# A change to a kernel

A Trainium2 kernel in Tile. Each change is traced through the code before it is run; then its result is given, and at the end why.

## The inputs

From the reference program:

~~~python
D_MODEL = 2048
BATCH = 1
SEQ = 256
DEPTH = 1
N_MIXERS = 3
EPS = 1e-6
GLA_HEADS = 4
GLA_DK = D_MODEL // 2
GLA_DV = D_MODEL
GLA_HK = GLA_DK // GLA_HEADS
GLA_HV = GLA_DV // GLA_HEADS
GLA_RANK = 16
GLA_TAU = 16.0
GLA_CHUNK = 64
GLA_IN = 2 * GLA_DK + 2 * GLA_DV + GLA_RANK
POOL_WINDOWS = (2, 4, 8, 16)
POOL_GROUPS = 4
POOL_GW = D_MODEL // POOL_GROUPS
DIFF_HEADS = 8
DIFF_HD = D_MODEL // DIFF_HEADS // 2
DIFF_VD = 2 * DIFF_HD
Q_BLOCK = 128
REL_BUCKETS = 32
REL_MAX_DIST = 128
FFN_HIDDEN = ((8 * D_MODEL + 3 * 256 - 1) // (3 * 256)) * 256
N_GLA = (DEPTH + 2) // N_MIXERS
N_POOL = (DEPTH + 1) // N_MIXERS
N_DIFF = DEPTH // N_MIXERS
D_HEAD = 128
NSA_HEADS = 8
NSA_KV_GROUPS = 2
NSA_Q_PER_KV = NSA_HEADS // NSA_KV_GROUPS
SB_HEADS = 8
MIX_WIDTH = (NSA_HEADS + SB_HEADS) * D_HEAD
NSA_KV_WIDTH = NSA_KV_GROUPS * D_HEAD
IN_WIDTHS = (NSA_HEADS * D_HEAD,) + (NSA_KV_WIDTH,) * 6 + (NSA_HEADS * 3,) + (SB_HEADS * D_HEAD,) * 3
IN_COLS = sum(IN_WIDTHS)
def setup_inputs(seed=0):
    out = dict(first_inputs(seed))
    for name, value in second_inputs(seed + 1).items():
        if name != "x":
            out[name + "_2"] = value
    return out
def setup_inputs(seed=0):
    import zlib
    import numpy as np
    out = dict(_drawn_inputs(seed))
    spreads = {}
    factors = {'gla_b_a': 3.096,
     'gla_g_norm': 5.999,
     't5_table_2': 3.016,
     'norm_mix_2': 5.576,
     'cmp_pos_k_2': 8.0,
     'cmp_pos_v_2': 8.0,
     'norm_mem_q_2': 8.0,
     'norm_mem_kv_2': 8.0,
     'norm_ffn_2': 58.432,
     'norm_final_2': 7.708}
    for name, (base, spread) in spreads.items():
        noise = np.random.default_rng([zlib.crc32(name.encode()), seed]).standard_normal(out[name].shape)
        drawn = base * np.exp(spread * noise) if base else spread * noise
        out[name] = __import__('jax').numpy.asarray(drawn.astype(out[name].dtype))
    for name, factor in factors.items():
        out[name] = (out[name] * factor).astype(out[name].dtype)
    return out
~~~

## The kernel

This version passes the check below. Parts that the changes do not touch are left out, as marked.

~~~python
import math
from contextlib import ExitStack
import numpy as np
import concourse.bass as bass
import concourse.tile as tile
from concourse import mybir
F32 = mybir.dt.float32
F32R = mybir.dt.float32r
U32 = mybir.dt.uint32
U8 = mybir.dt.uint8
AF = mybir.ActivationFunctionType
ALU = mybir.AluOpType
PSUM = bass.MemoryType.PSUM
DRAM = bass.MemoryType.DRAM
P = 128
T = 256
D = 2048
KT = D // P
EPS = 1e-6
FF = 5632
FCH = 4
FJ = FF // P // FCH
NEG = -1e30
LEVELS = (64, 32, 16, 8, 4, 2, 1)
N_SPILL = 56
LAG = 4
PER = 3
def weight_order(a):
    r = []
    def add(srcs, w=2048, pool=0):
        for n, s in enumerate(srcs):
            r.append((s, w, bool(pool) and n % pool == pool - 1))
    def rows(t, lo, hi):
        return [t[n] for n in range(lo, hi)]
    add([a["w_alr"]], KT * 16)
    add(rows(a["w_qk"], 0, 16))
    for h in range(4):
        add([a["w_v"][h, g] for g in range(4)])
    add(rows(a["w_r"], 0, 16))
    add(rows(a["w_go"], 0, 16))
    for c in range(FCH):
        add(rows(a["w_gu"], 2 * FJ * c, 2 * FJ * (c + 1)))
        add([a["w_dn"][c, n] for n in range(16)], FJ * P)
    add(rows(a["w_in2"], 0, 16))
    for c in range(2):
        add([a["w_in2v"][c, g] for g in range(4)])
    add(rows(a["w_in2"], 24, 32))
    add([a["w_in2v"][2, g] for g in range(4)])
    add([a["w_gate"]], KT * 24)
    add(rows(a["w_in2"], 16, 24))
    add(rows(a["w_mk"], 0, 4))
    add(rows(a["w_out2"], 0, 16))
    add(rows(a["w_mq"], 0, 4))
    add([a["w_mv"][g] for g in range(4)])
    add(rows(a["w_mo"], 0, 4))
    add(rows(a["w_pq"], 0, 16), pool=2)
    add(rows(a["peer_u"], 0, N_SPILL), pool=4)
    n = N_SPILL // 4
    for c in range(32 - n):
        add(rows(a["peer_u"], 4 * (n + c), 4 * (n + c) + 4))
        if c < n:
            add([a["peer_v"][c, d] for d in range(4)])
        add([a["peer_v"][n + c, d] for d in range(4)])
    for c in range(32 - n, n):
        add([a["peer_v"][c, d] for d in range(4)])
    return r
def build(tc, a, out, dbg=None):
# ... lines 68 to 70 left out
    with es:
        cp = es.enter_context(tc.tile_pool(name="consts", bufs=1))
        wp = es.enter_context(tc.tile_pool(name="weights", bufs=1))
        pl = es.enter_context(tc.tile_pool(name="ps_lin", bufs=4, space=PSUM))
        pa = es.enter_context(tc.tile_pool(name="ps_att", bufs=4, space=PSUM))
        dp = es.enter_context(tc.tile_pool(name="scratch", bufs=1, space=DRAM))
        last_pe = [None]
        def pin(ins):
            if last_pe[0] is not None:
                tc.add_manual_dep(ins.ins, last_pe[0], mybir.DependencyInfo(
                    mybir.DependencyClass.NoSync, mybir.DependencyReason.DATA), reason="order")
            last_pe[0] = ins.ins.name
        def mm(ps, l, r, start=True, stop=True, **kw):
            pin(nc.tensor.matmul(ps, l, r, start=start, stop=stop, **kw))
        def transpose(ps, src):
            pin(nc.tensor.transpose(ps, src, ident[:src.shape[0], :src.shape[0]]))
        def mm3(ps, lh, ll, rh, rl, start, stop):
            mm(ps, lh, rh, start, False)
            mm(ps, lh, rl, False, False)
            mm(ps, ll, rh, False, stop)
        fillers = []
        def pump(n=1):
            while n > 0 and fillers:
                try:
                    next(fillers[0])
                    n -= 1
                except StopIteration:
                    fillers.pop(0)
        def together(*gens):
            gens = list(gens)
            while gens:
                for g in list(gens):
                    try:
                        next(g)
                    except StopIteration:
                        gens.remove(g)
                yield
        def drain():
            while fillers:
                pump()
        def ctile(name, shape, dt=F32, src=None):
            t = cp.tile(list(shape), dt, name=name, tag=name)
            if src is not None:
                nc.sync.dma_start(t, src)
            return t
        x = ctile("x", [P, KT, T])
        gains = ctile("gains", [P, 7, KT], src=a["gains"])
        xh = ctile("xh", [P, KT, T], F32R)
        xl = ctile("xl", [P, KT, T], F32R)
# ... lines 120 to 122 left out
        ones = ctile("ones", [P, P])
# ... lines 124 to 128 left out
        rstd = ctile("rstd", [P, T])
        rcol = ctile("rcol", [P, 2])
        acc = ctile("acc", [P, 2, T])
        def split(h, l, src, eng=None):
            nc.scalar.activation(h, src, AF.Copy)
            (eng or nc.vector).tensor_tensor(l, src, h.bitcast(F32), ALU.subtract)
        order = weight_order(a)
        st = dict(next=0, ext=None, nr=2, nw=2, held=[])
        raw_free, w_free, ready = [0, 1], [0, 1], []
        def buffers(pool, nr=2, nw=2):
            st.update(ext=pool, nr=nr, nw=nw)
            for free, n in ((raw_free, nr), (w_free, nw)):
                free[:] = [i for i in free if i < n]
            for free, n, busy in ((raw_free, nr, []), (w_free, nw, [r[3] for r in ready] + st["held"])):
                free += [i for i in range(n) if i not in free and i not in busy]
        def wtile(tag, i, dt=F32):
            pool = wp if i < 2 else st["ext"]
            return pool.tile([P, 2048], dt, name=tag, tag=f"{tag}{i}", bufs=1)
        def raw_tile():
            i = raw_free.pop(0)
            raw_free.append(i)
            return wtile("wr", i)
        def load_ahead(most=99):
            while w_free and st["next"] < len(order) and most > 0:
                most -= 1
                src, w, pool = order[st["next"]]
                st["next"] += 1
                raw = raw_tile()
                nc.sync.dma_start(raw[:, :w], src)
                i = w_free.pop(0)
                h, l = wtile("wh", i, F32R), wtile("wl", i, F32R)
                split(h[:, :w], l[:, :w], raw[:, :w], nc.gpsimd if pool else None)
                ready.append((w, h, l, i))
        def weight(kt, n, hold=False):
            if not hold:
                w_free.extend(i for i in st["held"] if i < st["nw"])
                st["held"] = []
            load_ahead()
            w, h, l, i = ready.pop(0)
            st["held"].append(i)
            assert w == kt * n, (w, kt, n)
            v = lambda t: t[:, :w].rearrange("p (k n) -> p k n", n=n)
            return v(h), v(l)
        def lin(pairs, ah, al, evac, kt=KT, late=(), hook=None, rate=0):
            for j in range(pairs):
                ps = pl.tile([P, 2, T], F32, name="lin", tag="lin")
                if j == 0 and late:
                    ws = [weight(kt, P), weight(kt, P, hold=True)]
                    early = [k for k in range(kt) if k not in late]
                    for ks_ in (early, late):
                        for i, (wh, wl) in enumerate(ws):
                            for k in ks_:
                                first, end = i == 0 and k == early[0], k == late[-1]
                                mm(ps[:, i], wh[:, k], ah[:, k], first, False, skip_group_check=True)
                                mm(ps[:, i], wh[:, k], al[:, k], False, False, skip_group_check=True)
                                mm(ps[:, i], wl[:, k], ah[:, k], False, end, skip_group_check=True)
                else:
                    for i in range(2):
                        wh, wl = weight(kt, P)
                        for k in range(kt):
                            mm3(ps[:, i], wh[:, k], wl[:, k], ah[:, k], al[:, k], k == 0, k == kt - 1)
                        if i == 0:
                            pump(rate)
                if hook and j == 0:
                    hook()
                evac(j, ps)
                pump(rate)
        def lin_tok(ah, al, evac, rate=0):
            ps = [pl.tile([P, 512], F32, name="lin", tag="lin") for _ in range(2)]
# ... lines 198 to 209 left out
        def att():
            return pa.tile([P, 512], F32, name="att", tag="att")
        def feed(gi, j, src=None, h=None, l=None):
            src = x[:, 2 * j:2 * j + 2] if src is None else src
            h, l = (xh, xl) if h is None else (h, l)
            for i in range(2):
                k = 2 * j + i
                g = gains[:, gi, k:k + 1]
                nc.scalar.activation(h[:, k], src[:, i], AF.Copy, scale=g)
                nc.vector.scalar_tensor_tensor(l[:, k], src[:, i], g, h[:, k].bitcast(F32), ALU.mult, ALU.subtract)
            square(j, src)
        def square(j, src):
            if j == 0:
                nc.scalar.activation(acc, src, AF.Square)
            else:
                sq = cp.tile([P, 2, T], F32, name="sq", tag="sq", bufs=2)
                nc.scalar.activation(sq, src, AF.Square)
                nc.gpsimd.tensor_tensor(acc, acc, sq, ALU.add)
        def root(dst, ps, scale=1.0):
            t = cp.tile([P, T], F32, name="rt", tag="rt")[:, :ps.shape[1]]
            nc.scalar.activation(t, ps, AF.Sqrt, bias=eps, scale=scale)
            nc.vector.reciprocal(dst, t)
        def rms(cols=None, dst=None):
            ps = att()
            for i in range(2):
                mm(ps[:, :T], ones, acc[:, i], i == 0, i == 1)
            root(rstd if dst is None else dst, ps[:, :T])
            if cols is not None:
                ps = att()
                for tt in range(2):
                    for i in range(2):
                        mm(ps[:, tt:tt + 1], acc[:, i, tt * P:tt * P + P], ones[:, 0:1], i == 0, i == 1)
                root(cols, ps[:, 0:2])
        def rstd_b(n):
            return rstd[:, None, :].to_broadcast([P, n, T])
        def residual(gi=None):
            def evac(j, ps):
                xs = x[:, 2 * j:2 * j + 2]
                nc.vector.tensor_tensor(xs, ps, xs, ALU.add)
                if gi is not None:
                    feed(gi, j)
            return evac
        def show(name, t):
            if name in dbg:
                nc.sync.dma_start(dbg[name], t)
        with ExitStack() as e1:
            g0 = e1.enter_context(tc.tile_pool(name="gla0", bufs=1))
# ... lines 257 to 265 left out
            S0 = g0.tile([P, 4, T], F32, name="S0")
            S1 = g0.tile([P, 4, P], F32, name="S1")
            R = g0.tile([P, KT, T], F32, name="R")
            V, O, RH = {}, {}, {}
            def vtile():
                return g0.tile([P, 2, 512], F32, name="V", tag="V", bufs=5)
            with ExitStack() as e2:
                g1 = e2.enter_context(tc.tile_pool(name="gla1", bufs=1))
                masks = g1.tile([P, 8, P], U8, name="masks")
                E = lambda: g1.tile([P, 8, T], F32, name="E", tag="lv", bufs=2)
# ... lines 276 to 278 left out
                reset = g1.tile([P, T], F32, name="reset")
# ... lines 280 to 283 left out
                qT = g1.tile([P, 8, T], F32, name="qT")
                kT = g1.tile([P, 8, T], F32, name="kT")
                bT = g1.tile([P, 8, T], F32, name="bT")
                alr = g1.tile([16, T], F32, name="alr")
                ps = pl.tile([P, 2, T], F32, name="lin", tag="lin")
# ... lines 289 to 292 left out
                def first():
                    rms(cols=rcol)
                    nc.vector.tensor_tensor(alr, alr_ps[:16, 0], rstd[:16], ALU.mult)
                def decay():
                    z, y = bT, E()
                    for j in range(4):
                        ps = pa.tile([P, 2, T], F32, name="att", tag="att")
# ... lines 300 to 312 left out
                def scores(hf, lt, rt, mask):
                    sl = slice(hf * P, hf * P + P)
                    ps = pa.tile([P, 4, P], F32, name="att", tag="att")
                    for h in range(4):
                        for i in range(2):
                            mm(ps[:, h], lt[:, 2 * h + i, sl], rt[:, 2 * h + i, sl], i == 0, i == 1)
                    dst = S0[:, :, 0:P] if hf == 0 else S1[:, :, :]
                    mb = mask[:, None, :].to_broadcast([P, 4, P])
                    if lt is kT:
                        nc.vector.tensor_tensor(dst, ps, mb, ALU.mult)
                    else:
                        nc.vector.copy_predicated(dst, mb, ps)
                def level(hh):
                    W = E()
# ... lines 327 to 339 left out
                def level_halves():
                    b64 = bT.rearrange("p d (c j) -> p d c j", j=64)
                    W = E()
                    w64 = W.rearrange("p d (c j) -> p d c j", j=64)
                    last = b64[:, :, :, 63]
                    l01 = g1.tile([P, 8, 1], F32, name="l01")
# ... lines 346 to 356 left out
                def score_steps():
                    W = level_halves()
# ... lines 359 to 363 left out
                    ps = pa.tile([P, 4, P], F32, name="att", tag="att")
# ... lines 365 to 369 left out
                    for li in range(len(LEVELS)):
                        W = nxt
# ... lines 372 to 376 left out
                def out_steps():
                    for h in range(4):
                        o = O[h] = vtile().rearrange("p a (b t) -> p (a b) t", t=T)
                        osq = cp.tile([P, 2, T], F32, name="sq", tag="sq", bufs=2)
                        for j in range(2):
                            ps = pa.tile([P, 2, T], F32, name="att", tag="att")
# ... lines 383 to 389 left out
                            else:
                                s = cp.tile([P, 2, T], F32, name="sq", tag="sq", bufs=2)
# ... lines 392 to 397 left out
                        rh = RH[h] = g0.tile([P, T], F32, name="rh", tag="rh", bufs=2)
# ... lines 399 to 401 left out
                def evac_q(j, ps):
                    nc.vector.scalar_tensor_tensor(qT[:, 2 * j:2 * j + 2], ps, 1.0 / 16.0, rstd_b(2), ALU.mult, ALU.mult)
                def evac_k(j, ps):
                    nc.vector.tensor_tensor(kT[:, 2 * j:2 * j + 2], ps, rstd_b(2), ALU.mult)
# ... lines 406 to 413 left out
                    def evac_v(tt, ps, v=V[h]):
                        nc.vector.tensor_scalar(v[:, tt], ps, rcol[:, tt:tt + 1], None, ALU.mult)
                    lin_tok(xh, xl, evac_v, rate=1)
                rt = [0]
                def evac_r(j, ps):
                    t = R[:, 2 * j:2 * j + 2]
                    nc.vector.tensor_tensor(t, ps, rstd_b(2), ALU.mult)
                    nc.scalar.activation(t, t, AF.Silu)
# ... lines 422 to 425 left out
            g2 = e1.enter_context(tc.tile_pool(name="gla2", bufs=1))
            yh = g2.tile([P, KT, T], F32R, name="yh")
            yl = g2.tile([P, KT, T], F32R, name="yl")
            done = [0]
            def ready_pairs():
                while done[0] // 2 in RH and rt[0] > done[0]:
                    j = done[0]
                    y = g2.tile([P, 2, T], F32, name="y", tag="y", bufs=2)
                    for i in range(2):
                        k = 2 * j + i
                        nc.vector.scalar_tensor_tensor(y[:, i], R[:, k], g_norm[:, k % 4:k % 4 + 1],
                                                       O[j // 2][:, k % 4], ALU.mult, ALU.mult)
                    split(yh[:, 2 * j:2 * j + 2], yl[:, 2 * j:2 * j + 2], y)
                    done[0] += 1
# ... lines 440 to 450 left out
        with ExitStack() as e1:
            fp = e1.enter_context(tc.tile_pool(name="ffn", bufs=2))
            buffers(fp, 3, 3)
            for c in range(FCH):
                hh_ = fp.tile([P, FJ, T], F32R, name="hh", tag="hh")
                hl_ = fp.tile([P, FJ, T], F32R, name="hl", tag="hl")
                def evac_gu(j, ps):
                    gu = fp.tile([P, 2, T], F32, name="gu", tag="gu")
                    nc.vector.tensor_tensor(gu, ps, rstd_b(2), ALU.mult)
                    sg = fp.tile([P, T], F32, name="sg", tag="sg")
                    nc.scalar.activation(sg, gu[:, 0], AF.Silu)
                    hv = fp.tile([P, T], F32, name="hv", tag="hv")
                    nc.gpsimd.tensor_tensor(hv, sg, gu[:, 1], ALU.mult)
                    split(hh_[:, j], hl_[:, j], hv)
# ... lines 465 to 471 left out
        SC = P ** -0.5
        mkv = ExitStack()
        mk = mkv.enter_context(tc.tile_pool(name="memkv", bufs=1))
        memK = mk.tile([P, 4, T], F32, name="memK")
        mrstd = mk.tile([P, T], F32, name="mrstd")
        mrcol = mk.tile([P, 2], F32, name="mrcol")
        with ExitStack() as e1:
            m0 = e1.enter_context(tc.tile_pool(name="mix0", bufs=1))
            oh = m0.tile([P, 16, T], F32R, name="oh")
            ol = m0.tile([P, 16, T], F32R, name="ol")
            qn = m0.tile([P, 8, T], F32, name="qn")
            kvn = m0.tile([P, 8, T], F32, name="kvn")
            vn = m0.tile([P, 2, 512], F32, name="vn")
            gt = m0.tile([P, 2, 8, 3], F32, name="gt")
            kc = m0.tile([P, 30], F32, name="kc")
            vc = m0.tile([15, 2, P], F32, name="vc")
            cw2 = m0.tile([P, 2, P], F32, name="cw2")
            nc.sync.dma_start(cw2, a["cmp_w2"])
            pos = m0.tile([P, 2, 32], F32, name="pos")
            nc.sync.dma_start(pos, a["cmp_pos"])
            blk = m0.tile([P, 32, 30], F32, name="blk")
            skew = dp.tile([P, 8 * 384], F32, name="skew")
            with ExitStack() as e2:
                b0 = e2.enter_context(tc.tile_pool(name="sbq", bufs=1))
                e3 = e2.enter_context(ExitStack())
                bp = e3.enter_context(tc.tile_pool(name="bias", bufs=1))
                oneh = bp.tile([33, 384], F32, name="oneh")
                nc.sync.dma_start(oneh, a["onehot"])
                tab = bp.tile([33, 8], F32, name="tab")
                nc.gpsimd.memset(tab, NEG)
                nc.sync.dma_start(tab[0:32], a["t5"])
                def bias_steps():
                    for h in range(8):
                        tb = bp.tile([33, P], F32, name="tb", tag="tb", bufs=2)
                        nc.vector.tensor_copy(tb, tab[:, h:h + 1].to_broadcast([33, P]))
                        ps = att()
                        mm(ps[:, 0:384], tb, oneh)
                        sg = bp.tile([P, 384], F32, name="sg", tag="sg", bufs=2)
                        nc.scalar.activation(sg, ps[:, 0:384], AF.Copy)
                        nc.sync.dma_start(skew[:, h * 384:h * 384 + 384], sg)
                        yield
                sp_ = None
                def scaled(dst, o=0):
                    def evac(j, ps):
                        nc.vector.scalar_tensor_tensor(dst[:, 2 * (j + o):2 * (j + o) + 2], ps, SC, rstd_b(2), ALU.mult, ALU.mult)
                    return evac
                def plain(dst, o=0):
                    def evac(j, ps):
                        nc.vector.tensor_tensor(dst[:, 2 * (j + o):2 * (j + o) + 2], ps, rstd_b(2), ALU.mult)
                    return evac
                def tok(dst, off):
                    def evac(tt, ps):
                        nc.vector.tensor_scalar(dst[:, tt, off:off + 512], ps, rcol[:, tt:tt + 1], None, ALU.mult)
                    return evac
                qs = b0.tile([P, 8, T], F32, name="qs")
                ks = b0.tile([P, 8, T], F32, name="ks")
                vs = b0.tile([P, 2, 1024], F32, name="vs")
                lin(1, xh, xl, scaled(qs), hook=lambda: rms(cols=rcol))
                fillers.append(bias_steps())
                lin(3, xh, xl, scaled(qs, 1), rate=1)
                lin(4, xh, xl, plain(ks), rate=1)
# ... lines 533 to 536 left out
                sp_ = e2.enter_context(tc.tile_pool(name="sb", bufs=2))
                tri = sp_.tile([P, 2, P], F32, name="tri", bufs=1)
                nc.sync.dma_start(tri, a["tri"])
                sbm = sp_.tile([P, 2, 384], F32, name="sbm", bufs=1)
                nc.sync.dma_start(sbm, a["sbm"])
                Z, S, Wt = {}, {}, {}
                def sb_z(h):
                    ps = Z[h] = att()
                    mm(ps[:, 0:T], ks[:, h, 0:P], qs[:, h], True, False, skip_group_check=True)
                    mm(ps[:, T:384], ks[:, h, P:T], qs[:, h, P:T], False, False, skip_group_check=True)
                    l = sp_.tile([P, 384], F32, name="l", tag="l")
                    nc.scalar.activation(l, ps[:, 0:384], AF.Abs)
                    nc.scalar.activation(l, l, AF.Exp, scale=-1.0)
                    nc.scalar.activation(l, l, AF.Ln, bias=one)
                    s = S[h] = sp_.tile([P, 384], F32, name="s", tag="s")
                    nc.vector.scalar_tensor_tensor(s, ps[:, 0:384], 0.0, l, ALU.max, ALU.add)
                    nc.vector.tensor_tensor(s, s, sbm[:, 0], ALU.mult)
                def sb_w(h):
                    ps, s = Z[h], S[h]
                    mm(ps[:, 0:T], tri[:, 0], s[:, 0:T], False, False, skip_group_check=True)
                    mm(ps[:, T:384], tri[:, 0], s[:, T:384], False, True, skip_group_check=True)
                    mm(ps[:, P:T], tri[:, 1], s[:, T:384], False, True, skip_group_check=True)
                    w = Wt[h] = sp_.tile([P, 384], F32, name="w", tag="w")
                    nc.vector.scalar_tensor_tensor(w, ps[:, 0:384], 0.0, sbm[:, 1], ALU.min, ALU.add)
                    nc.scalar.activation(w, w, AF.Exp)
                def sb_o(h):
                    w = Wt[h]
                    po = att()
                    mm(po[:, 0:T], vs[:, 0, h * P:h * P + P], w[:, 0:T], True, False)
                    mm(po[:, P:T], vs[:, 1, h * P:h * P + P], w[:, T:384], False, True)
                    split(oh[:, 8 + h], ol[:, 8 + h], po[:, 0:T])
                def sb_steps():
                    for r in range(10):
                        if r < 8:
                            sb_z(r)
                        if 1 <= r < 9:
                            sb_w(r - 1)
                        if r >= 2:
                            sb_o(r - 2)
                        yield
                CW = {}
                def cmp_steps():
                    for kv in range(2):
# ... lines 580 to 584 left out
                        yield
                        ps = att()
                        for q in range(4):
                            if q % 2 == 0:
                                raw = raw_tile()
                                nc.sync.dma_start(raw, a["cmp_w1"][kv, q // 2])
                            for i in range(8):
                                n = q * 8 + i
                                c = (n % 16) * P
                                mm(ps[:30, 0:P], blk[:, n], raw[:, c:c + P], n == 0, n == 31)
                            yield
                        hid = m0.tile([30, P], F32, name="hid")
                        nc.scalar.activation(hid, ps[:30, 0:P], AF.Gelu_apprx_tanh)
# ... lines 598 to 600 left out
                        hT = m0.tile([P, 30], F32, name="hT")
# ... lines 602 to 622 left out
                gl_ = m0.tile([24, T], F32, name="gl")
# ... lines 624 to 627 left out
                for tt in range(2):
                    transpose(pt[:, tt * 24:tt * 24 + 24], gl_[:, tt * P:tt * P + P])
                nc.scalar.activation(gt.rearrange("p a h b -> p (a h b)"), pt[:, 0:48], AF.Sigmoid)
                lin(1, xh, xl, scaled(qn, 1), rate=1)
                drain()
            with ExitStack() as e2:
                np_ = e2.enter_context(tc.tile_pool(name="nsa", bufs=1))
                biasm = np_.tile([P, 8, 384], F32, name="biasm")
# ... lines 636 to 638 left out
                bcm = np_.tile([P, 2, 8, 15], F32, name="bcm")
# ... lines 640 to 642 left out
                pc = np_.tile([P, 2, 8, 15], F32, name="pc")
                cm = np_.tile([P, 2, 8, 15], F32, name="cm")
                nc.vector.tensor_single_scalar(cm, bcm, 0.5 * NEG, ALU.is_gt)
                def cmp_probs(g):
# ... lines 647 to 652 left out
                    red = np_.tile([P, 2, 4], F32, name="red", tag="red", bufs=2)
# ... lines 654 to 666 left out
                def head_l(h, br):
# ... lines 668 to 671 left out
                    L = Ls[h, br] = np_.tile([P, 384], F32, name="L", tag="L", bufs=4)
                    nc.vector.tensor_tensor(L, ps[:, 0:384], biasm[:, h], ALU.add)
                    mx = np_.tile([P, 4], F32, name="mx", tag="mx", bufs=4)
# ... lines 675 to 682 left out
                def head_t(h, br):
                    pt = att()
                    for b in range(3):
                        transpose(pt[:, b * P:b * P + P], Ls[h, br][:, b * P:b * P + P])
                    pT = Ps[h, br] = np_.tile([P, 384], F32, name="pT", tag="pT", bufs=4)
                    nc.scalar.activation(pT, pt[:, 0:384], AF.Copy)
                    if br == 0:
                        pt = att()
                        for tt in range(2):
                            transpose(pt[:15, tt * P:tt * P + P], pc[:, tt, h])
                        cT = Ps[h, 2] = np_.tile([15, T], F32, name="cT", tag="cT", bufs=2)
                        nc.scalar.activation(cT, pt[:15, 0:T], AF.Copy)
                def head_o(h):
                    g = h // 4
                    po = att()
                    mm(po[:, 0:T], vc[:, g], Ps[h, 2], True, False)
                    for br in range(2):
                        v0 = br * T + g * P
                        pT = Ps[h, br]
                        mm(po[:, 0:T], vn[:, 0, v0:v0 + P], pT[:, 0:T], False, False)
                        mm(po[:, P:T], vn[:, 1, v0:v0 + P], pT[:, T:384], False, br == 1)
                    split(oh[:, h], ol[:, h], po[:, 0:T])
                def nsa_steps():
                    cmp_probs(0)
                    yield
                    n = 16
                    for r in range(n + 5):
                        if r == 5:
                            cmp_probs(1)
                            yield
                        if r < n:
                            head_l(r // 2, r % 2)
                        if 2 <= r < n + 2:
                            head_t((r - 2) // 2, r % 2)
                        if r >= 5 and r % 2 == 1 and (r - 5) // 2 < 8:
                            head_o((r - 5) // 2)
                        yield
                fillers.append(nsa_steps())
                lin(1, xh, xl, scaled(qn, 2), rate=1)
                lin(1, xh, xl, scaled(qn, 3), rate=1)
                for c in range(4):
                    mt = np_.tile([P, 4, T], F32, name="mt", tag="mt", bufs=2)
                    nc.sync.dma_start(mt, a["memT"][:, 4 * c:4 * c + 4])
                    for i in range(2):
                        feed(4, 2 * c + i, mt[:, 2 * i:2 * i + 2])
                def evac_mk(j, ps):
                    nc.vector.tensor_tensor(memK[:, 2 * j:2 * j + 2], ps, mrstd[:, None, :].to_broadcast([P, 2, T]), ALU.mult)
# ... lines 730 to 734 left out
        with ExitStack() as e1:
            mp = e1.enter_context(tc.tile_pool(name="memat", bufs=2))
            qm = mp.tile([P, 4, T], F32, name="qm", bufs=1)
            oh = mp.tile([P, 4, T], F32R, name="moh", bufs=1)
            ol = mp.tile([P, 4, T], F32R, name="mol", bufs=1)
            memV = mp.tile([P, 2, 512], F32, name="memV", bufs=1)
            mh = mp.tile([P, KT, T], F32R, name="mh", bufs=1)
            ml = mp.tile([P, KT, T], F32R, name="ml", bufs=1)
            def evac_mq(j, ps):
                nc.vector.scalar_tensor_tensor(qm[:, 2 * j:2 * j + 2], ps, SC, rstd_b(2), ALU.mult, ALU.mult)
            mL, mP = {}, {}
            def mem_l(h):
                ps = pa.tile([P, 2, T], F32, name="att", tag="att")
                for tt in range(2):
                    mm(ps[:, tt], qm[:, h, tt * P:tt * P + P], memK[:, h])
                mx = mp.tile([P, 4], F32, name="mmx", tag="mmx")
                nc.vector.tensor_reduce(mx[:, 0:2], ps, axis=mybir.AxisListType.X, op=ALU.max, negate=True)
                L = mL[h] = mp.tile([P, 2, T], F32, name="mL", tag="mL", bufs=3)
                for tt in range(2):
                    nc.scalar.activation(L[:, tt], ps[:, tt], AF.Exp, bias=mx[:, tt:tt + 1], accum_out=mx[:, 2 + tt:3 + tt])
                nc.vector.reciprocal(mx[:, 2:4], mx[:, 2:4])
                for tt in range(2):
                    nc.vector.tensor_scalar(L[:, tt], L[:, tt], mx[:, 2 + tt:3 + tt], None, ALU.mult)
            def mem_t(h):
                pt = pa.tile([P, 2, T], F32, name="att", tag="att")
                for mt_ in range(2):
                    for tt in range(2):
                        transpose(pt[:, mt_, tt * P:tt * P + P], mL[h][:, tt, mt_ * P:mt_ * P + P])
                pT = mP[h] = mp.tile([P, 2, T], F32, name="mpT", tag="mpT", bufs=4)
                nc.scalar.activation(pT, pt, AF.Copy)
            def mem_steps():
                for r in range(6):
                    if r < 4:
                        mem_l(r)
                    if r >= 2:
                        mem_t(r - 2)
                    yield
            lin(2, xh, xl, evac_mq, hook=rms)
            for j in range(8):
                mt = mp.tile([P, 2, T], F32, name="mt2", tag="mt2")
# ... lines 775 to 781 left out
            def evac_mv(tt, ps):
                nc.vector.tensor_scalar(memV[:, tt], ps, mrcol[:, tt:tt + 1], None, ALU.mult)
# ... lines 784 to 791 left out
            for n4 in range(4):
                wh, wl = weight(16, P)
                ps = [pl.tile([P, 2, T], F32, name="lin", tag="lin") for _ in range(2)]
# ... lines 795 to 804 left out
        gD = dp.tile([8, P, P * 32], F32, name="gD")
        aD = dp.tile([N_SPILL // 4, P, 4 * T], F32, name="aD")
        with ExitStack() as e1:
            hp = e1.enter_context(tc.tile_pool(name="peer", bufs=2))
            buffers(hp, 3, 3)
            def u_pair(dst):
                def evac(j, ps):
                    am = hp.tile([P, 2, T], F32, name="am", tag="am")
                    nc.vector.tensor_tensor(am, ps, rstd_b(2), ALU.mult)
                    nc.scalar.activation(dst, am, AF.Gelu_apprx_tanh)
                lin(1, xh, xl, evac)
            with ExitStack() as e2:
                gp = e2.enter_context(tc.tile_pool(name="slots", bufs=1))
                iota = gp.tile([P, P], F32, name="iota")
                nc.sync.dma_start(iota, a["iota"])
                gh = gp.tile([P, T], F32R, name="gh")
                gl = gp.tile([P, T], F32R, name="gl")
                iaT = gp.tile([P, T], F32, name="iaT")
                ibT = gp.tile([P, T], F32, name="ibT")
                spilled = [0]
                def u_spill():
                    c, j = spilled[0] // 2, spilled[0] % 2
                    spilled[0] += 1
                    g_ = gp.tile([P, 2, T], F32, name="ga", tag="ga", bufs=2)
                    u_pair(g_)
                    nc.sync.dma_start(aD[c].rearrange("p (a t) -> p a t", t=T)[:, 2 * j:2 * j + 2], g_)
                e3 = e2.enter_context(ExitStack())
                rp = e3.enter_context(tc.tile_pool(name="route", bufs=2))
                sk = rp.tile([P, 16, P], F32, name="sk", bufs=1)
                nc.sync.dma_start(sk, a["sub_keys"])
                bs = rp.tile([P, 2, 8, 16], F32, name="bs", bufs=1)
                ia = rp.tile([P, 2, 8, 16], F32, name="ia", bufs=1)
                ib = rp.tile([P, 2, 8, 16], F32, name="ib", bufs=1)
                def top16(vals, src, idx):
                    s2 = rp.tile([P, T], F32, name="s2", tag="s2")[:, :src.shape[1]]
                    nc.vector.max(vals[:, 0:8], src)
                    nc.vector.match_replace(s2, vals[:, 0:8], src, -3.0e38)
                    nc.vector.max(vals[:, 8:16], s2)
                    nc.vector.max_index(idx[:, 0:8], vals[:, 0:8], src)
                    nc.vector.max_index(idx[:, 8:16], vals[:, 8:16], s2)
                def route(h, q):
                    sc = pa.tile([P, 2, 2, P], F32, name="att", tag="att")
# ... lines 847 to 849 left out
                    tv = rp.tile([P, 2, 2, 16], F32, name="tv", tag="tv")
                    ti = rp.tile([P, 2, 2, 16], U32, name="ti", tag="ti")
                    tf = rp.tile([P, 2, 2, 16], F32, name="tf", tag="tf")
                    ss = rp.tile([P, 2, 2, P], F32, name="ss", tag="ss")
# ... lines 854 to 859 left out
                    cd = rp.tile([P, 2, 112], F32, name="cd", tag="cd")
# ... lines 861 to 866 left out
                    ci = rp.tile([P, 2, 16], U32, name="ci", tag="ci")
                    for tt in range(2):
                        top16(bs[:, tt, h], cd[:, tt], ci[:, tt])
                    cs = rp.tile([P, 2, 32], U32, name="cs", tag="cs")
# ... lines 871 to 873 left out
                    sf = rp.tile([P, 2, 32], F32, name="sf", tag="sf")
                    nc.gpsimd.tensor_copy(sf, cs)
                    cf = rp.tile([P, 2, 32], F32, name="cf", tag="cf")
# ... lines 877 to 881 left out
                    for p, dst in ((0, ia), (1, ib)):
                        e = rp.tile([P, 32, 16], F32, name="e", tag="e")
# ... lines 884 to 891 left out
                def evac_pq(j, ps):
                    q = rp.tile([P, 2, T], F32, name="q", tag="q", bufs=3)
                    nc.scalar.activation(q, ps, AF.Copy)
                    qq.append(q)
# ... lines 896 to 903 left out
                gv = rp.tile([P, 16, 16], F32, name="gv", bufs=1)
                gs = rp.tile([P, 16], F32, name="gs", bufs=1)
# ... lines 906 to 911 left out
                gT = rp.tile([P, T], F32, name="gT", bufs=1)
# ... lines 913 to 920 left out
                rp = e2.enter_context(tc.tile_pool(name="gates", bufs=2))
                AB = {}
                def gates_rows(n):
# ... lines 924 to 926 left out
                    A = rp.tile([P, 4, P], F32R, name="A", tag="A", bufs=PER + 1)
                    B = rp.tile([P, 4, P], F32, name="B", tag="B")
                    Bh = rp.tile([P, 4, P], F32R, name="Bh", tag="Bh", bufs=PER + 1)
                    Bl = rp.tile([P, 4, P], F32R, name="Bl", tag="Bl", bufs=PER + 1)
                    nc.vector.tensor_tensor(A, io, bc(iaT), ALU.is_equal)
                    nc.vector.tensor_tensor(B, io, bc(ibT), ALU.is_equal)
                    nc.gpsimd.tensor_tensor(Bh, B, bc(gh.bitcast(F32)), ALU.mult)
                    nc.gpsimd.tensor_tensor(Bl, B, bc(gl.bitcast(F32)), ALU.mult)
                    AB[n] = A, Bh, Bl
                stage = [None]
                def gates(n):
                    A, Bh, Bl = AB.pop(n)
                    q, b = n // 8, n % 8
                    if b == 0:
                        stage[0] = rp.tile([P, P, 32], F32, name="stage", tag="stage")
                    ps = pa.tile([P, 4, P], F32, name="att", tag="att")
                    for i in range(4):
                        mm(ps[:, i], A[:, i], Bh[:, i], True, False)
                        mm(ps[:, i], A[:, i], Bl[:, i], False, True)
                    nc.scalar.activation(stage[0][:, :, 4 * b:4 * b + 4].rearrange("p b t -> p t b"), ps, AF.Copy)
                    if b == 7:
                        nc.sync.dma_start(gD[q], stage[0].rearrange("p b t -> p (b t)"))
# ... lines 949 to 958 left out
            vp = e1.enter_context(tc.tile_pool(name="peerv", bufs=2))
            H = {}
            def v_prep(c, ga):
                G = vp.tile([P, 8, 4 * 32], F32, name="G", tag="G")
# ... lines 963 to 965 left out
                if ga is None:
                    ga = vp.tile([P, 4, T], F32, name="ga3", tag="ga3")
                    nc.sync.dma_start(ga.rearrange("p a t -> p (a t)"), aD[c])
                hh_ = vp.tile([P, 4, T], F32R, name="ph", tag="ph")
                hl_ = vp.tile([P, 4, T], F32R, name="pl", tag="pl")
# ... lines 971 to 975 left out
            def v_chunk(c, last):
                hh_, hl_ = H.pop(c)
                for dq in range(4):
                    wh, wl = weight(4, 512)
                    for j in range(2):
                        ps = pl.tile([P, 2, T], F32, name="lin", tag="lin")
# ... lines 982 to 991 left out
            for c in range(32 - nch):
                ga = vp.tile([P, 4, T], F32, name="ga2", tag="ga2")
# ... lines 994 to 1002 left out
        with ExitStack() as e1:
            op = e1.enter_context(tc.tile_pool(name="fin", bufs=4))
            rms()
            for j in range(8):
                s = slice(2 * j, 2 * j + 2)
                y = op.tile([P, 2, T], F32, name="y", tag="y", bufs=8)
# ... lines 1009 to 1013 left out
def tiles(w):
    K, N = w.shape
    return w.reshape(K // P, P, N // P, P).transpose(2, 1, 0, 3).reshape(N // P, P, K)
def pieces(w):
    N = w.shape[1]
    return w.reshape(4, 4, P, N // 512, 512).transpose(3, 0, 2, 1, 4).reshape(N // 512, 4, P, 2048)
def cols(w):
    n = w.shape[1]
    return w.reshape(KT, P, n).transpose(1, 0, 2).reshape(P, KT * n)
# ... lines 1023 to 1044 left out
    qn, kc, vc, ks, vs, kw, vw, gt, qb, kb, vb = [w[:, o[j]:o[j + 1]] for j in range(11)]
# ... lines 1046 to 1057 left out
    r["w_pq"] = tiles(i["peer_w_q_2"][0])
# ... lines 1059 to 1079 left out
def kernel(**inputs):
# ... lines 1081 to 1084 left out
    aps = {k: nc.dram_tensor("in_" + k, v.shape, mybir.dt.from_np(v.dtype), kind="ExternalInput").ap()
           for k, v in arrays.items()}
    out = nc.dram_tensor("out_T", (P, KT, T), F32, kind="ExternalOutput").ap()
# ... lines 1088 to 1093 left out
~~~

## The check

Each version is built for the chip and then run in the instruction-level simulator with its race detector on. The run must end, and the outputs must be finite and agree with the reference within bounds. A version can fail by a data race, a semaphore race, a deadlock, NaN or inf, wrong values, a read of memory that it has not written, or a refusal by the build. The simulator fills memory that was never written with NaN and refuses most reads of bytes that still belong to an earlier tile. Tile gives a tile its slot at its first write; tiles of one tag take their slots in the order in which the code first writes them, while other ready work may be reordered; a deadlock over slots is found when the kernel is built.

## Change 1, to the kernel above

~~~diff
--- before.py
+++ after.py
@@ -22,14 +22,13 @@
 FJ = FF // P // FCH
 NEG = -1e30
 LEVELS = (64, 32, 16, 8, 4, 2, 1)
-N_SPILL = 56
+N_SPILL = 64
 LAG = 4
 PER = 3
 def weight_order(a):
     r = []
-    def add(srcs, w=2048, pool=0):
-        for n, s in enumerate(srcs):
-            r.append((s, w, bool(pool) and n % pool == pool - 1))
+    def add(srcs, w=2048, share=False):
+        r.extend((s, w, share) for s in srcs)
     def rows(t, lo, hi):
         return [t[n] for n in range(lo, hi)]
     add([a["w_alr"]], KT * 16)
@@ -53,8 +52,9 @@
     add(rows(a["w_mq"], 0, 4))
     add([a["w_mv"][g] for g in range(4)])
     add(rows(a["w_mo"], 0, 4))
-    add(rows(a["w_pq"], 0, 16), pool=2)
-    add(rows(a["peer_u"], 0, N_SPILL), pool=4)
+    add(rows(a["w_pq"], 0, 16), share=True)
+    add(rows(a["peer_u"], 0, 2 * LAG), share=True)
+    add(rows(a["peer_u"], 2 * LAG, N_SPILL))
     n = N_SPILL // 4
     for c in range(32 - n):
         add(rows(a["peer_u"], 4 * (n + c), 4 * (n + c) + 4))
@@ -88,6 +88,8 @@
             mm(ps, lh, rh, start, False)
             mm(ps, lh, rl, False, False)
             mm(ps, ll, rh, False, stop)
+        def tables(name):
+            tc.keep_in_program_order(nc.scalar.preload_act_table_set(name))
         fillers = []
         def pump(n=1):
             while n > 0 and fillers:
@@ -129,9 +131,12 @@
         rstd = ctile("rstd", [P, T])
         rcol = ctile("rcol", [P, 2])
         acc = ctile("acc", [P, 2, T])
-        def split(h, l, src, eng=None):
+        def split(h, l, src, share=False):
             nc.scalar.activation(h, src, AF.Copy)
-            (eng or nc.vector).tensor_tensor(l, src, h.bitcast(F32), ALU.subtract)
+            w = src.shape[1]
+            parts = [(nc.vector, 0, w)] if not share else [(nc.vector, 0, 5 * w // 8), (nc.gpsimd, 5 * w // 8, w)]
+            for eng, lo, hi in parts:
+                eng.tensor_tensor(l[:, lo:hi], src[:, lo:hi], h.bitcast(F32)[:, lo:hi], ALU.subtract)
         order = weight_order(a)
         st = dict(next=0, ext=None, nr=2, nw=2, held=[])
         raw_free, w_free, ready = [0, 1], [0, 1], []
@@ -151,13 +156,13 @@
         def load_ahead(most=99):
             while w_free and st["next"] < len(order) and most > 0:
                 most -= 1
-                src, w, pool = order[st["next"]]
+                src, w, share = order[st["next"]]
                 st["next"] += 1
                 raw = raw_tile()
                 nc.sync.dma_start(raw[:, :w], src)
                 i = w_free.pop(0)
                 h, l = wtile("wh", i, F32R), wtile("wl", i, F32R)
-                split(h[:, :w], l[:, :w], raw[:, :w], nc.gpsimd if pool else None)
+                split(h[:, :w], l[:, :w], raw[:, :w], share)
                 ready.append((w, h, l, i))
         def weight(kt, n, hold=False):
             if not hold:
@@ -221,24 +226,28 @@
         def square(j, src):
             if j == 0:
                 nc.scalar.activation(acc, src, AF.Square)
+                return
+            sq = cp.tile([P, 2, T], F32, name="sq", tag="sq", bufs=2)
+            nc.scalar.activation(sq, src, AF.Square)
+            if j < 7:
+                nc.gpsimd.tensor_tensor(acc, acc, sq, ALU.add)
             else:
-                sq = cp.tile([P, 2, T], F32, name="sq", tag="sq", bufs=2)
-                nc.scalar.activation(sq, src, AF.Square)
-                nc.gpsimd.tensor_tensor(acc, acc, sq, ALU.add)
+                st["sq"] = sq
         def root(dst, ps, scale=1.0):
             t = cp.tile([P, T], F32, name="rt", tag="rt")[:, :ps.shape[1]]
             nc.scalar.activation(t, ps, AF.Sqrt, bias=eps, scale=scale)
             nc.vector.reciprocal(dst, t)
         def rms(cols=None, dst=None):
             ps = att()
-            for i in range(2):
-                mm(ps[:, :T], ones, acc[:, i], i == 0, i == 1)
+            sums = [t[:, i] for t in (acc, st["sq"]) for i in range(2)]
+            for n, t in enumerate(sums):
+                mm(ps[:, :T], ones, t, n == 0, n == 3)
             root(rstd if dst is None else dst, ps[:, :T])
             if cols is not None:
                 ps = att()
                 for tt in range(2):
-                    for i in range(2):
-                        mm(ps[:, tt:tt + 1], acc[:, i, tt * P:tt * P + P], ones[:, 0:1], i == 0, i == 1)
+                    for n, t in enumerate(sums):
+                        mm(ps[:, tt:tt + 1], t[:, tt * P:tt * P + P], ones[:, 0:1], n == 0, n == 3)
                 root(cols, ps[:, 0:2])
         def rstd_b(n):
             return rstd[:, None, :].to_broadcast([P, n, T])
@@ -526,7 +535,10 @@
                 qs = b0.tile([P, 8, T], F32, name="qs")
                 ks = b0.tile([P, 8, T], F32, name="ks")
                 vs = b0.tile([P, 2, 1024], F32, name="vs")
-                lin(1, xh, xl, scaled(qs), hook=lambda: rms(cols=rcol))
+                def norm_mix():
+                    rms(cols=rcol)
+                    tables("natural_log_exp_and_others")
+                lin(1, xh, xl, scaled(qs), hook=norm_mix)
                 fillers.append(bias_steps())
                 lin(3, xh, xl, scaled(qs, 1), rate=1)
                 lin(4, xh, xl, plain(ks), rate=1)
@@ -544,7 +556,7 @@
                     ps = Z[h] = att()
                     mm(ps[:, 0:T], ks[:, h, 0:P], qs[:, h], True, False, skip_group_check=True)
                     mm(ps[:, T:384], ks[:, h, P:T], qs[:, h, P:T], False, False, skip_group_check=True)
-                    l = sp_.tile([P, 384], F32, name="l", tag="l")
+                    l = sp_.tile([P, 384], F32, name="l", tag="l", bufs=3)
                     nc.scalar.activation(l, ps[:, 0:384], AF.Abs)
                     nc.scalar.activation(l, l, AF.Exp, scale=-1.0)
                     nc.scalar.activation(l, l, AF.Ln, bias=one)
@@ -556,7 +568,7 @@
                     mm(ps[:, 0:T], tri[:, 0], s[:, 0:T], False, False, skip_group_check=True)
                     mm(ps[:, T:384], tri[:, 0], s[:, T:384], False, True, skip_group_check=True)
                     mm(ps[:, P:T], tri[:, 1], s[:, T:384], False, True, skip_group_check=True)
-                    w = Wt[h] = sp_.tile([P, 384], F32, name="w", tag="w")
+                    w = Wt[h] = sp_.tile([P, 384], F32, name="w", tag="l", bufs=3)
                     nc.vector.scalar_tensor_tensor(w, ps[:, 0:384], 0.0, sbm[:, 1], ALU.min, ALU.add)
                     nc.scalar.activation(w, w, AF.Exp)
                 def sb_o(h):
@@ -584,17 +596,24 @@
                                                     pos[:, kv, :, None].to_broadcast([P, 32, 15]), ALU.add)
                         yield
                         ps = att()
-                        for q in range(4):
-                            if q % 2 == 0:
-                                raw = raw_tile()
-                                nc.sync.dma_start(raw, a["cmp_w1"][kv, q // 2])
-                            for i in range(8):
-                                n = q * 8 + i
-                                c = (n % 16) * P
-                                mm(ps[:30, 0:P], blk[:, n], raw[:, c:c + P], n == 0, n == 31)
+                        for q in range(2):
+                            raw = raw_tile()
+                            nc.sync.dma_start(raw, a["cmp_w1"][kv, q])
                             yield
+                            for i in range(16):
+                                n = q * 16 + i
+                                mm(ps[:30, 0:P], blk[:, n], raw[:, i * P:i * P + P], n == 0, n == 31)
                         hid = m0.tile([30, P], F32, name="hid")
-                        nc.scalar.activation(hid, ps[:30, 0:P], AF.Gelu_apprx_tanh)
+                        he = m0.tile([30, P], F32, name="he")
+                        nc.scalar.activation(hid, ps[:30, 0:P], AF.Copy)
+                        nc.vector.tensor_tensor(he, hid, hid, ALU.mult)
+                        nc.vector.tensor_scalar(he, he, 0.044715, 1.0, ALU.mult, ALU.add)
+                        nc.vector.tensor_tensor(he, he, hid, ALU.mult)
+                        nc.vector.tensor_scalar(he, he, -50.0, None, ALU.max)
+                        nc.scalar.activation(he, he, AF.Exp, scale=-2.0 * math.sqrt(2.0 / math.pi))
+                        nc.vector.tensor_scalar(he, he, 1.0, None, ALU.add)
+                        nc.vector.reciprocal(he, he)
+                        nc.vector.tensor_tensor(hid, hid, he, ALU.mult)
                         yield
                         pt = att()
                         transpose(pt[:, 0:30], hid)
@@ -627,7 +646,11 @@
                 pt = att()
                 for tt in range(2):
                     transpose(pt[:, tt * 24:tt * 24 + 24], gl_[:, tt * P:tt * P + P])
-                nc.scalar.activation(gt.rearrange("p a h b -> p (a h b)"), pt[:, 0:48], AF.Sigmoid)
+                g48 = gt.rearrange("p a h b -> p (a h b)")
+                nc.vector.tensor_scalar(g48, pt[:, 0:48], -80.0, None, ALU.max)
+                nc.scalar.activation(g48, g48, AF.Exp, scale=-1.0)
+                nc.vector.tensor_scalar(g48, g48, 1.0, None, ALU.add)
+                nc.vector.reciprocal(g48, g48)
                 lin(1, xh, xl, scaled(qn, 1), rate=1)
                 drain()
             with ExitStack() as e2:
@@ -720,11 +743,10 @@
                 fillers.append(nsa_steps())
                 lin(1, xh, xl, scaled(qn, 2), rate=1)
                 lin(1, xh, xl, scaled(qn, 3), rate=1)
-                for c in range(4):
-                    mt = np_.tile([P, 4, T], F32, name="mt", tag="mt", bufs=2)
-                    nc.sync.dma_start(mt, a["memT"][:, 4 * c:4 * c + 4])
-                    for i in range(2):
-                        feed(4, 2 * c + i, mt[:, 2 * i:2 * i + 2])
+                for j in range(8):
+                    mt = np_.tile([P, 2, T], F32, name="mt", tag="mt", bufs=3)
+                    nc.sync.dma_start(mt, a["memT"][:, 2 * j:2 * j + 2])
+                    feed(4, j, mt)
                 def evac_mk(j, ps):
                     nc.vector.tensor_tensor(memK[:, 2 * j:2 * j + 2], ps, mrstd[:, None, :].to_broadcast([P, 2, T]), ALU.mult)
                 lin(2, xh, xl, evac_mk, hook=lambda: rms(cols=mrcol, dst=mrstd), rate=2)
@@ -926,24 +948,26 @@
                     io = iota[:, None, :].to_broadcast([P, 4, P])
                     A = rp.tile([P, 4, P], F32R, name="A", tag="A", bufs=PER + 1)
                     B = rp.tile([P, 4, P], F32, name="B", tag="B")
-                    Bh = rp.tile([P, 4, P], F32R, name="Bh", tag="Bh", bufs=PER + 1)
-                    Bl = rp.tile([P, 4, P], F32R, name="Bl", tag="Bl", bufs=PER + 1)
+                    Bg = rp.tile([P, 4, 2, P], F32R, name="Bg", tag="Bg", bufs=PER + 1)
                     nc.vector.tensor_tensor(A, io, bc(iaT), ALU.is_equal)
                     nc.vector.tensor_tensor(B, io, bc(ibT), ALU.is_equal)
-                    nc.gpsimd.tensor_tensor(Bh, B, bc(gh.bitcast(F32)), ALU.mult)
-                    nc.gpsimd.tensor_tensor(Bl, B, bc(gl.bitcast(F32)), ALU.mult)
-                    AB[n] = A, Bh, Bl
+                    nc.gpsimd.tensor_tensor(Bg[:, :, 0], B, bc(gh.bitcast(F32)), ALU.mult)
+                    nc.gpsimd.tensor_tensor(Bg[:, :, 1], B, bc(gl.bitcast(F32)), ALU.mult)
+                    AB[n] = A, Bg
                 stage = [None]
                 def gates(n):
-                    A, Bh, Bl = AB.pop(n)
+                    A, Bg = AB.pop(n)
                     q, b = n // 8, n % 8
                     if b == 0:
                         stage[0] = rp.tile([P, P, 32], F32, name="stage", tag="stage")
-                    ps = pa.tile([P, 4, P], F32, name="att", tag="att")
-                    for i in range(4):
-                        mm(ps[:, i], A[:, i], Bh[:, i], True, False)
-                        mm(ps[:, i], A[:, i], Bl[:, i], False, True)
-                    nc.scalar.activation(stage[0][:, :, 4 * b:4 * b + 4].rearrange("p b t -> p t b"), ps, AF.Copy)
+                    for j in range(2):
+                        ps = pa.tile([P, 2, 2, P], F32, name="att", tag="att")
+                        for i in range(2):
+                            mm(ps[:, i], A[:, 2 * j + i], Bg[:, 2 * j + i])
+                        low = rp.tile([P, 2, P], F32, name="low", tag="low")
+                        nc.scalar.activation(low, ps[:, :, 1], AF.Copy)
+                        t = 4 * b + 2 * j
+                        nc.vector.tensor_tensor(stage[0][:, :, t:t + 2].rearrange("p b t -> p t b"), ps[:, :, 0], low, ALU.add)
                     if b == 7:
                         nc.sync.dma_start(gD[q], stage[0].rearrange("p b t -> p (b t)"))
                 made = used = 0
~~~

### Trace

**Step 1: the diff, in order.**
- `N_SPILL` goes 56→64. It sizes `aD` and the order of the `peer_u` and `peer_v` weights.
- `weight_order` carries a `share` flag for `w_pq` and the first `2 * LAG` = 8 `peer_u` rows.
- `tables(name)` is a new helper that preloads an activation table set.
- `split` may cut the subtraction between VectorE and GpSimd, writing column ranges of `l`.
- `square` leaves the j = 7 tile in `st["sq"]`; `rms` sums four [P, T] slices from `acc` and `sq`.
- `norm_mix` is a hook: `rms`, then the preload.
- `sb_z`/`sb_w`: `l` and `w` share tag `l`, bufs 3.
- `cmp_steps`: raw DMA, yield, 16 matmuls; gelu built from Exp in `hid` and a new `he`.
- The gate sigmoid is built from Exp in `gt`.
- `mt` becomes [P, 2, T] with bufs 3.
- Gates: `Bg` [P, 4, 2, P], two PSUM tiles per call, new `low`, VectorE writes `stage`.

**Step 2: spill order.** With n = 64 // 4 = 16, `for c in range(32 - n)` runs c = 0..15. c = 0 adds u rows 64..67, v 0, v 16. c = 15 adds u rows 124..127, v 15, v 31. `range(16, 16)` is empty. Every v chunk 0..31 occurs once, and u rows 0..127 once (8 + 56 + 64). `aD` has 16 rows, enough for c = 0..15. `u_spill` needs 32 calls, the last at c = 15, j = 1. The loops that drive it and `nch` are partly left out; the printed `range(32 - nch)` has the same form as the weight list. Nothing printed contradicts it.

**Step 3: `split`.** For w = 2048, 5·2048 // 8 = 1280: VectorE writes 0..1280, GpSimd 1280..2048. The ranges are disjoint and cover the tile; all operands are SBUF, so GpSimd is legal. Does a consumer wait for both? Both writes are recorded on the same `wl` tile that `mm` reads. For `y` [P, 2, T], `src.shape[1]` is 2 and `l[:, 0:2]` is the whole tile. For a [P, T] source it is the full 256 columns. An unseen call that passed an engine would just be truthy and still cover the tile.

**Step 4: `square` and `rms`.** j = 0 writes `acc`; j = 1..6 add; j = 7 only stores `sq`. The four slices `acc[:,0]`, `acc[:,1]`, `sq[:,0]`, `sq[:,1]` give the same sum, with start at n = 0 and stop at n = 3. In the column form, tt = 1's start clears the bank's written bits, but column 0 is already finished and is not accumulated again.

Can the stored tile lose its slot, or block one? Tag `sq` has two slots. With the stored tile and one more still live, a third first write before `rms` would wait on a later read. `out_steps` also draws from the tag, but it follows `first()`, whose `rms` comes earlier, and it must finish its `O` and `RH` before the `w_go` residual feeds. The memory feed is followed by its own `rms(cols=mrcol, dst=mrstd)`, the residual feed by `hook=rms`. `acc` has one copy, so j = 0 of a new round already needed the previous `rms` behind it. Closed.

**Step 5: tag `l`, three slots.** First writes run l0, l1, w0, l2, w1, l3, w2, l4. At the end w7 (r = 8) takes l7's slot. Every wait points to an earlier instruction, so no cycle forms.

**Step 6: `cmp_steps`.** Can the raw tile be overtaken across the new yield? The old raw was also held over one yield (q even to q odd); the new one spans one yield too. With two raw slots: cmp takes slot 0, the next `weight` loads slot 1, and a second `weight` would load slot 0 while cmp's reads are still to come. That load serves the weight after it, because `load_ahead` runs one ahead, so a pump before the third call places the cmp matmuls ahead of its consumer. The pump points near the gate are left out; every printed `rate=1` loop in `lin` pumps after each weight. PSUM: cmp's `ps`, Z[r], Z[r-1] and `po` make four, and `pa` has four.

Indices: q = 0 gives n = 0..15, columns i·128; q = 1 gives n = 16..31 on the second half. This matches `(n % 16) * P`.

**Step 7: the gelu.** `he` = max(h(1 + 0.044715h²), −50); exp(−1.5958·he) peaks near exp(79.8) ≈ 4.5e34, finite. hid·1/(1+e) is the tanh form exactly, since (1 + tanh u)/2 = 1/(1 + e^(−2u)). `he` is written before its first read. The sigmoid clamps at −80; exp(80) ≈ 5.5e34, finite. VectorE reads one PSUM input and writes fp32 SBUF.

**Step 8: table preload.** It stands after the Sqrt of `rms`, and its set holds exp and ln. The Trainium skill's page "ScalarE: Activation LUTs" says a missing function would give a wrong result, but also that a load is normally placed before each activation that needs one. Later Sqrt and Gelu uses rest on that placement. The builder's treatment of the new helper is not shown.

**Step 9: `mt`.** Loads cover `memT` 0:2 to 14:16, eight feeds with j = 0..7. Space is 6 KiB against 8.

**Step 10: gates.** `ps` is 2·2·128·4 = 2048 bytes, one bank. Each matmul writes 256 columns with start and stop. i = 1's start clears bits only and nothing accumulates later; the page "PSUM — Partial Sum Buffer" states that data stays. Output [P, 2, P] matches `Bg[:, 2j+i]`. `stage` slice t = 4b + 2j, two wide: b = 0 gives 0, 2; b = 7 gives 28, 30. Rearranged it is [P, 2, P], matching `ps[:, :, 0]` and `low`. VectorE has one PSUM operand. The sum hi + lo is the old value up to rounding. ACT and VectorE share the bank, but VectorE's add reads `low`, so it follows the ACT copy.

**Step 11: space in the gates phase, bytes.** Printed consts: 16384 + 448 + 32768 + 512 + 1024 + 8 + 2048 + 4096 + 1024 = 58312, plus about 600 for unseen small ones such as `ident`. Weights 49152. Peer: 24576 + 4096 = 28672. Slots: 512 + 4096 + 4096 = 8704. Gates: 8192 + 4096 + 16384 + 32768 + 2048 = 63488. Total about 208900 against about 212800 (about 208 KiB). About 4 KiB remain. `memkv` (5 KiB) must be closed by then; its close is in unseen lines, though its last use, `mrcol` in `evac_mv`, is before this phase. The growth here is 2048 bytes.

**Step 12: weighing.** No fault is found in the printed lines. The riskiest new access is the read of `st["sq"]` in `rms`, closed by the single `acc`, which already forces each `rms` between feed rounds. Left over are the narrow gates space and the unseen spill loop with 64 rows. The forecast is that the version passes.

Verdict before the run: it passes the check (chance of passing: 80 in 100).

### Result

The version passed the check.

## Why change 1 passed

A near version produced NaN or inf:

~~~text
NonfiniteError: dt.float32@he_13526_set:[[128, 30], [1, 128]]_acted has 130 nonfinite elements, 3.3854166666666665%
~~~

From that version to this one:

~~~diff
--- before.py
+++ after.py
@@ -610,4 +610,5 @@
                         nc.vector.tensor_scalar(he, he, 0.044715, 1.0, ALU.mult, ALU.add)
                         nc.vector.tensor_tensor(he, he, hid, ALU.mult)
+                        nc.vector.tensor_scalar(he, he, -50.0, None, ALU.max)
                         nc.scalar.activation(he, he, AF.Exp, scale=-2.0 * math.sqrt(2.0 / math.pi))
                         nc.vector.tensor_scalar(he, he, 1.0, None, ALU.add)
@@ -647,5 +648,6 @@
                     transpose(pt[:, tt * 24:tt * 24 + 24], gl_[:, tt * P:tt * P + P])
                 g48 = gt.rearrange("p a h b -> p (a h b)")
-                nc.scalar.activation(g48, pt[:, 0:48], AF.Exp, scale=-1.0)
+                nc.vector.tensor_scalar(g48, pt[:, 0:48], -80.0, None, ALU.max)
+                nc.scalar.activation(g48, g48, AF.Exp, scale=-1.0)
                 nc.vector.tensor_scalar(g48, g48, 1.0, None, ALU.add)
                 nc.vector.reciprocal(g48, g48)
~~~

The riskiest place is the hand-built gelu. `scale=-2.0 * math.sqrt(2.0 / math.pi)` is about -1.5958, and fp32 overflows once the Exp argument passes about 88.7, so `he` below about -55.6 gives inf. Since `he` is h + 0.044715h³, an h near -10.1 is enough.

The line that keeps it finite is `nc.vector.tensor_scalar(he, he, -50.0, None, ALU.max)`: the argument then stays at or below about 79.8 and the exponential near 4.5e34. Adding 1 and taking the reciprocal stay finite, and the product with `hid` is practically 0, as gelu should be there.

The near version lacks that line. Its message names `he` after the activation ("_acted"), with 130 nonfinite elements of 30 × 128 = 3840, which is 3.385 %. By arithmetic, inf would turn into a reciprocal of 0 and a harmless product; that is not run, because the check refuses inf on the way.

The same diff adds the -80 clamp before the Exp on `g48`. The message does not mention `g48`, so whether these inputs need that clamp is not run. With it, exp(80) is about 5.5e34. The deciding rule, no inf on the way, comes from the check and the message; the limit is fp32 arithmetic.

On a chip. No chip run of this version is shown, and a pass in the simulator leaves that open.

The trace in hindsight. Step 7 decided it: it quoted the -50 and -80 clamps and bounded both exponentials (4.5e34 and 5.5e34, both recounted as right). Step 12 ranked the `st["sq"]` read as riskiest, though the near run broke at the Exp of step 7.

Step 5 has one statement that does not follow from its own list of first writes: "w7 (r = 8) takes l7's slot". Counting first writes from 0, l7 is number 13 and w7 number 15; with three slots w7 may as well take the slot of number 12, w5, last read by `sb_o(5)` at r = 7. The wait still points backwards.

Step 11's sums recount correctly. Steps 2, 6, 8 and 11 leaned on left-out lines or an unseen helper; the pass settles for the checker the spill loop, the raw slots, the preload and the space.

To carry over. When a gelu or sigmoid is rebuilt from Exp and the check refuses inf on the way, bound the Exp argument after its scale against about 88.7 and find the clamp that holds it there, even if a later reciprocal would turn inf into 0.
